# Semaphore ordering of the GpSimd one-hot path in a hand-synchronised softmax-minus-one-hot kernel

A Trainium2 kernel in Tile, reviewed for correctness before it was run.

## The reference

~~~python
import numpy as np
def setup_inputs():
    batch, seq_len, vocab = 8, 1024, 8192
    logits = np.random.randn(batch, seq_len, vocab).astype(np.float32)
    labels = np.random.randint(0, vocab, (batch, seq_len)).astype(np.int32)
    return {
        "logits": logits,
        "labels": labels,
    }
def reference(logits: np.ndarray, labels: np.ndarray) -> np.ndarray:
    logits_max = np.max(logits, axis=-1, keepdims=True)
    exp_logits = np.exp(logits - logits_max)
    softmax = exp_logits / np.sum(exp_logits, axis=-1, keepdims=True)
    batch, seq_len, vocab = logits.shape
    one_hot = np.zeros_like(logits)
    batch_idx = np.arange(batch)[:, None]
    seq_idx = np.arange(seq_len)[None, :]
    one_hot[batch_idx, seq_idx, labels] = 1.0
    return (softmax - one_hot).astype(np.float32)
import numpy as _np_drawn
_drawn = setup_inputs
def setup_inputs():
    _np_drawn.random.seed(115843249)
    return _drawn()
~~~

## The kernel before

This version failed with a data race:

~~~text
RaceCondition: Single-core race (core 0)
READ(pool_iota_70) without proper synchronization with prior op WRITE(pool_iota_70) which is Pool instruction #9, but this READ is only synchronized with Pool instructions through #7.
Prior Instruction I-80 :  PL Iota out=[dt.int16@pool_iota_70_set:[[2048, 128], [1, 2048]]] pattern=[[1, 2048]] base=0 channel_multiplier=0  update:S[pool]++1
Current Instruction I-94 :  PL TensorScalarPtr wait:S[dve]>=2 out=[dt.bfloat16@one_hot_71_set:[[2048, 128], [1, 2048]]] in=[dt.int16@pool_iota_70_set:[[2048, 128], [1, 2048]], dt.float32@lab_65_set:[[64, 128], [1, 1]]] op0=AluOpType.is_equal reverse0=False op1=AluOpType.bypass reverse1=False apply_transpose=False is_tensor_scalar_addr=False is_scalar_tensor_tensor=False is_tensor_tensor_scan=False negate_second_output=False  update:S[pool]++1
~~~

~~~python
from contextlib import ExitStack
import concourse.bass as bass
import concourse.tile as tile
from concourse import mybir
from concourse._compat import with_exitstack
P = 128
G = 2
SLOTS = 3
POOL_COLS = 2048
LOADS = "rwwrrrrhhhhhhhhhhhhhhhhhhhhhwwrr"
STORES = "rrhrwhhhhhhhhhhhhhhhhhhhhwrrrrrr"
@with_exitstack
def kernel_body(
    ctx: ExitStack,
    tc: tile.TileContext,
    logits: bass.AP,
    labels: bass.AP,
    out: bass.AP,
):
    nc = tc.nc
    fp32 = mybir.dt.float32
    i32 = mybir.dt.int32
    i16 = mybir.dt.int16
    Act = mybir.ActivationFunctionType
    Alu = mybir.AluOpType
    x_nv = logits.flatten_outer_dims()
    o_nv = out.flatten_outer_dims()
    N, V = x_nv.shape
    T = N // P
    B = T // G
    lab_bp = labels.rearrange("a b -> (a b)").rearrange("(b q) -> b q", q=G * P)
    x_b = x_nv.rearrange("(b p j) v -> b p j v", p=P, j=G)
    o_b = o_nv.rearrange("(b p j) v -> b p j v", p=P, j=G)
    const = ctx.enter_context(tc.tile_pool(name="const", bufs=1))
    psum = ctx.enter_context(tc.tile_pool(name="psum", bufs=1, space=bass.MemoryType.PSUM))
    X = const.tile([P, SLOTS, G, V], fp32)
    lab_raw = const.tile([B, G * P], labels.dtype)
    lab_f = const.tile([B, G, P], fp32)
    ident = const.tile([B, B], fp32)
    lab = const.tile([P, G, B], fp32)
    m, s, r = (const.tile([P, T], fp32, name=n) for n in ("m", "s", "r"))
    iota = psum.tile([P, V], i16)
    lab_ps = iota[:].bitcast(fp32)[:, :T].rearrange("p (j b) -> p j b", j=G)
    pool_iota = const.tile([P, POOL_COLS], i16)
    one_hot = const.tile([P, POOL_COLS], mybir.dt.bfloat16)
    with tc.tile_critical():
        sem = tc.alloc_semaphore
        got = [[sem(f"got{i}{q}") for q in range(2)] for i in range(SLOTS)]
        put = [[sem(f"put{i}{q}") for q in range(2)] for i in range(SLOTS)]
        done = [sem(f"done{i}") for i in range(SLOTS * G)]
        lab_got, dve, act, pe, pool = (sem(n) for n in ("lab_got", "dve", "act", "pe", "pool"))
        count = {}
        def run(engine, waits, counter, method, **operands):
            waits = list(dict.fromkeys(waits))
            for w in waits[:-1]:
                engine.wait_ge(*w)
            instruction = getattr(engine, method)(**operands)
            for w in waits[-1:]:
                instruction._wait_ge(*w)
            step = 16 if method == "dma_start" else 1
            instruction.then_inc(counter, step)
            count[counter.name] = count.get(counter.name, 0) + step
            return counter, count[counter.name]
        w_raw = run(nc.scalar, [], lab_got, "dma_start", out=lab_raw[:], in_=lab_bp)
        w = run(nc.gpsimd, [], pool, "memset", ap=ident[:], constant=0.0)
        w_ident = run(
            nc.gpsimd, [w], pool, "affine_select",
            out=ident[:], in_=ident[:], compare_op=Alu.not_equal, fill=1.0,
            base=0, pattern=[[-1, B]], channel_multiplier=1,
        )
        made = X[:, SLOTS - 1, G - 1, :].bitcast(i16)[:, :V]
        w_made = run(
            nc.gpsimd, [], pool, "iota", out=made, pattern=[[1, V]], base=0, channel_multiplier=0
        )
        run(
            nc.gpsimd, [], pool, "iota",
            out=pool_iota[:], pattern=[[1, POOL_COLS]], base=0, channel_multiplier=0,
        )
        step = mybir.dt.size(labels.dtype) // 4
        lab32 = lab_raw[:].bitcast(i32).rearrange("b (p j s) -> b j p s", j=G, s=step)
        w_lab = run(nc.vector, [w_raw], dve, "tensor_copy", out=lab_f[:], in_=lab32[:, :, :, 0])
        for j in range(G):
            w = run(
                nc.tensor, [w_ident, w_lab], pe, "transpose",
                out=lab_ps[:, j, :], in_=lab_f[:, j, :], identity=ident[:],
            )
        w_turned = run(nc.vector, [w], dve, "tensor_copy", out=lab[:], in_=lab_ps)
        w_iota = run(
            nc.vector, [w_turned, w_made], dve, "tensor_scalar",
            out=iota[:].bitcast(i32), in0=made.bitcast(i32), scalar1=0, scalar2=None, op0=Alu.bitwise_or,
        )
        every, rows = slice(0, P), slice(0, G)
        PIECES = {
            "r": [(every, slice(j, j + 1)) for j in range(G)],
            "h": [(slice(i, P, 2), rows) for i in range(2)],
            "w": [(every, rows)],
        }
        def meets(a, b):
            sets = [[set(range(*d.indices(n))) for d, n in zip(p, (P, G))] for p in (a, b)]
            return all(x & y for x, y in zip(*sets))
        loaded, stored, finished = {}, {}, []
        last_made = [((every, slice(G - 1, G)), w_iota)]
        def load(b):
            loaded[b] = []
            before = stored.get(b - SLOTS, last_made if b == SLOTS - 1 else [])
            for q, piece in enumerate(PIECES[LOADS[b]]):
                ps, js = piece
                free = [w for other, w in before if meets(piece, other)]
                w = run(
                    nc.sync, free, got[b % SLOTS][q], "dma_start",
                    out=X[ps, b % SLOTS, js, :], in_=x_b[b, ps, js, :],
                )
                loaded[b].append((piece, w))
        def store(t):
            b, j = divmod(t, G)
            stored.setdefault(b, [])
            for q, piece in enumerate(PIECES[STORES[b]]):
                ps, js = piece
                if js.stop != j + 1:
                    continue
                w = run(
                    nc.scalar, [finished[t]], put[b % SLOTS][q], "dma_start",
                    out=o_b[b, ps, js, :], in_=X[ps, b % SLOTS, js, :],
                )
                stored[b].append((piece, w))
        def row(t):
            return X[:, t // G % SLOTS, t % G, :]
        def row_max(t):
            b, j = divmod(t, G)
            arrived = [w for piece, w in loaded[b] if meets(piece, (every, slice(j, j + 1)))]
            return run(
                nc.vector, arrived, dve, "tensor_reduce",
                out=m[:, t : t + 1], in_=row(t), axis=mybir.AxisListType.X, op=Alu.max, negate=True,
            )
        load(0)
        w_max = row_max(0)
        for t in range(T):
            x = row(t)
            label = lab[:, t % G, t // G : t // G + 1]
            w = run(
                nc.scalar, [w_max], act, "activation",
                out=x, in_=x, func=Act.Exp, bias=m[:, t : t + 1], scale=1.0, accum_out=s[:, t : t + 1],
            )
            w_sum = run(nc.vector, [w], dve, "reciprocal", out=r[:, t : t + 1], in_=s[:, t : t + 1])
            run(
                nc.gpsimd, [w_turned] if t == 0 else [], pool, "tensor_scalar",
                out=one_hot[:], in0=pool_iota[:], scalar1=label, scalar2=None, op0=Alu.is_equal,
            )
            if t + 1 < T:
                if (t + 1) % G == 0:
                    load((t + 1) // G)
                w_max = row_max(t + 1)
            if t > 0:
                store(t - 1)
            n = 1 if t + 1 < T else 2
            cols = [slice(i * V // n, (i + 1) * V // n) for i in range(n)]
            scaled = [
                run(
                    nc.scalar, [w_sum], act, "activation",
                    out=x[:, c], in_=x[:, c], func=Act.Copy, bias=0.0, scale=r[:, t : t + 1],
                )
                for c in cols
            ]
            c = slice(0, POOL_COLS)
            run(
                nc.gpsimd, [scaled[0]], done[t % (SLOTS * G)], "tensor_tensor",
                out=x[:, c], in0=x[:, c], in1=one_hot[:], op=Alu.subtract,
            )
            for c, w in zip(cols, scaled):
                c = slice(max(c.start, POOL_COLS), c.stop)
                w = run(
                    nc.vector, [w], done[t % (SLOTS * G)] if c.stop == V else dve, "scalar_tensor_tensor",
                    out=x[:, c], in0=iota[:, c], scalar=label, in1=x[:, c],
                    op0=Alu.is_equal, op1=Alu.subtract, reverse1=True,
                )
            finished.append(w)
        store(T - 1)
        for b in range(B - SLOTS, B):
            for _, w in stored[b]:
                nc.scalar.wait_ge(*w)
_INS = ['logits', 'labels']
_OUTS = [((8, 1024, 8192), 'float32')]
def kernel(**inputs):
    import numpy as _np
    import concourse.bacc as _bacc
    import concourse.tile as _tile
    from concourse import mybir as _mybir
    from concourse.bass_utils import run_bass_kernel_spmd as _run
    nc = _bacc.Bacc("TRN2", target_bir_lowering=False, num_devices=1)
    arrays, args = {}, []
    for name in _INS:
        a = _np.ascontiguousarray(inputs[name])
        if a.dtype.kind in "iu":
            a = a.astype(_np.int64)
        arrays[f"in_{name}_dram"] = a
        args.append(nc.dram_tensor(f"in_{name}_dram", a.shape, _mybir.dt.from_np(a.dtype), kind="ExternalInput").ap())
    for i, (shape, dtype) in enumerate(_OUTS):
        dt = _mybir.dt.from_np(_np.dtype(dtype))
        args.append(nc.dram_tensor(f"out_{i}_dram", shape, dt, kind="ExternalOutput").ap())
    with _tile.TileContext(nc) as tc:
        kernel_body(tc, *args)
    r = _run(nc, [arrays], core_ids=[0])
    got = tuple(r.results[0][f"out_{i}_dram"] for i in range(len(_OUTS)))
    return got[0]
~~~

## The change

The kernel computes softmax minus one-hot over 64 row tiles, with GpSimd subtracting the one-hot in the first 2048 columns and VectorE in the other 6144. The change makes every dependence inside the GpSimd path an explicit semaphore wait. The one-hot build waits for the `pool_iota` fill, the subtract waits for the one-hot build, and the next build waits for the previous subtract before it overwrites `one_hot`. The handle `w_pool` carries that order from one trip to the next.

~~~diff
--- before.py
+++ after.py
@@ -71,9 +71,9 @@
         made = X[:, SLOTS - 1, G - 1, :].bitcast(i16)[:, :V]
         w_made = run(
             nc.gpsimd, [], pool, "iota", out=made, pattern=[[1, V]], base=0, channel_multiplier=0
         )
-        run(
+        w_pool = run(
             nc.gpsimd, [], pool, "iota",
             out=pool_iota[:], pattern=[[1, POOL_COLS]], base=0, channel_multiplier=0,
         )
         step = mybir.dt.size(labels.dtype) // 4
@@ -141,10 +141,10 @@
                 nc.scalar, [w_max], act, "activation",
                 out=x, in_=x, func=Act.Exp, bias=m[:, t : t + 1], scale=1.0, accum_out=s[:, t : t + 1],
             )
             w_sum = run(nc.vector, [w], dve, "reciprocal", out=r[:, t : t + 1], in_=s[:, t : t + 1])
-            run(
-                nc.gpsimd, [w_turned] if t == 0 else [], pool, "tensor_scalar",
+            w_hot = run(
+                nc.gpsimd, [w_turned, w_pool] if t == 0 else [w_pool], pool, "tensor_scalar",
                 out=one_hot[:], in0=pool_iota[:], scalar1=label, scalar2=None, op0=Alu.is_equal,
             )
             if t + 1 < T:
                 if (t + 1) % G == 0:
@@ -161,10 +161,10 @@
                 )
                 for c in cols
             ]
             c = slice(0, POOL_COLS)
-            run(
-                nc.gpsimd, [scaled[0]], done[t % (SLOTS * G)], "tensor_tensor",
+            w_pool = run(
+                nc.gpsimd, [w_hot, scaled[0]], done[t % (SLOTS * G)], "tensor_tensor",
                 out=x[:, c], in0=x[:, c], in1=one_hot[:], op=Alu.subtract,
             )
             for c, w in zip(cols, scaled):
                 c = slice(max(c.start, POOL_COLS), c.stop)
~~~

## The check

The check is the build for the chip, then a run in the instruction-level simulator with its race detector on. The run must end, and the outputs must be finite and agree with the reference within bounds. The ways it can end:

A. it passes
B. a data race: two accesses to the same memory (SBUF, PSUM or DRAM) that nothing orders, a PSUM bank conflict among them
C. a semaphore race: a wait that different increments can meet, or an increment or clear that is not ordered with a wait and can change what the wait sees
D. deadlock or hang: instructions wait on each other for ever, whether the build finds the cycle, the simulator stops, or the run times out
E. NaN or inf turns up in an output or on the way
F. wrong values: finite, but they differ from the reference by more than the check allows
G. a read of memory that was never written or still holds another tile's data, or an access out of bounds
H. the build refuses the kernel: no space, an operand or instruction that the hardware rules do not allow, or a check of the builder such as low-precision accumulation
I. the chip stops the program with an error

## The review, before the run

**The reported race.** `pool` counts memset 1, affine_select 2, `made` 3, `pool_iota` 4, and only GpSimd increments it. At t=0 the build waits for `w_turned` (dve 2) and `w_pool` (pool 4). The read of `pool_iota` is now ordered, and so is the read of `lab`. Closed.

**`one_hot`, write then read.** `w_hot` is pool 5 at t=0 and pool 5+t later. The subtract waits `[w_hot, scaled[0]]`. Closed.

**`one_hot`, read then overwrite.** From t=1 the build waits `[w_pool]`, where `w_pool` is what the subtract's `run(...)` returned. That subtract increments `done[t % (SLOTS * G)]`, not `pool`. At t=0 the handle is therefore (done0, 1).

VectorE's `scalar_tensor_tensor` increments the same semaphore in the same trip: `done[t % (SLOTS * G)] if c.stop == V else dve`. Both instructions wait for act 2 and nothing orders one against the other. Either can take done0 from 0 to 1.

The t=1 build on GpSimd waits for done0 >= 1, so VectorE's increment alone can meet it while the subtract is still reading `one_hot`. If GpSimd increments first, VectorE's increment is still unordered with that wait. The pattern recurs: at t=7 the wait is done0 >= 3, with GpSimd and VectorE both adding to 2.

By time GpSimd probably finishes first, with 2048 columns against 6144 and VectorE also running `row_max(t + 1)` beforehand. In-order issue would probably keep the values right as well. Neither makes the wait unambiguous. This place deserves the least trust.

**`done` as the stores use it.** `finished[t]` is an even count: 2 for the first use, 4 for the second. Both increments are needed. The next user of done0 is t=6, whose work follows `scaled` on ScalarE, behind store(0)'s wait in the same queue. Safe. The scheme works only for waits on the full pair, which the new wait is not.

**PSUM.** The transposes write `lab_ps`, and VectorE copies it after pe 2. `w_iota` then overwrites all eight banks after dve 2 and pool 3, writing as i32. Only VectorE touches PSUM afterwards. Its reads are ordered through act, which waited for dve 5 or later. Safe.

**`X` slots.** `made` lies in slot 2, row 1, and load(2) waits for `w_iota` through `last_made`. Later loads wait for every stored piece they meet. "h" and "w" stores cover both rows and wait only for the odd row's `done`. The even row is earlier in order on both GpSimd and VectorE, so it is covered.

**`got` and `put`.** Counts rise by 16 per DMA. When a piece shape changes, the next increment still follows the earlier waits, because `row_max(t + 1)` precedes the subtraction of row t on VectorE. Safe.

**Same-engine order on x.** Exp is act 1, the reciprocal waits for it, and `scaled` waits for the reciprocal. The column ranges 0:2048 and 2048:8192 are disjoint. At t=63 `scaled[0]` covers 0:4096, enough for GpSimd. VectorE's first half increments `dve` and its second half `done`. Safe.

**Deadlock.** GpSimd's waits on itself are all for earlier instructions, and the load, compute and store chain moves forward. None found.

**Space, dtypes, numerics.** SBUF holds about 209,024 bytes per partition, inside 208 KiB, and PSUM is exactly 16 KiB. The earlier version reached simulation with the same operands. Labels up to 8191 are exact in i16 and fp32, and the row maximum is subtracted before Exp. The token order `(b p j)` agrees between logits and labels.

Chances: A 0.20, B 0.10, C 0.63, D 0.01, E 0.01, F 0.02, G 0.01, H 0.01, I 0.01.

Forecast: C

## The result

The version failed with a semaphore race.

~~~text
SemaphoreRace: Pool (I-103) waits for semaphore $112 done0 >= 1, which can be met by DVE (I-100) (incremented it to 1) and also by Pool (I-99) (incremented it to 2): on hardware the wait may pass after either.
~~~

## The repair

A later version passed the same check. Against the failing version:

~~~diff
--- before.py
+++ after.py
@@ -162,7 +162,7 @@
                 for c in cols
             ]
             c = slice(0, POOL_COLS)
-            w_pool = run(
+            run(
                 nc.gpsimd, [w_hot, scaled[0]], done[t % (SLOTS * G)], "tensor_tensor",
                 out=x[:, c], in0=x[:, c], in1=one_hot[:], op=Alu.subtract,
             )
@@ -174,6 +174,7 @@
                     op0=Alu.is_equal, op1=Alu.subtract, reverse1=True,
                 )
             finished.append(w)
+            w_pool = w
         store(T - 1)
         for b in range(B - SLOTS, B):
             for _, w in stored[b]:
~~~

## Which parts matter

Each of these was run through the same check:

- only the part of the repair at lines 165 to 165 (from `w_pool = run(`) of the failing version: failed with a data race ("RaceCondition: Single-core race (core 0) / WRITE(one_hot_71) without proper synchronization with prior op READ(one_hot_71) which is Pool instruction #11, but this WRITE is only synchronized with Pool instructions through #10. / Prior Instruction I-99 :  PL TensorTensor wait:S[act]>=2 out=[dt.float32@X_61_set:[[49152, 128], [1, 2048]]] in=[dt.float32@X_61_set:[[49152, 128], [1, 2048]], dt.bfloat16@one_hot_71_set:[[2048, 128], [1, 2048]]] op=AluOpType.subtract  update:S[done0]++1")
- only the part of the repair at lines 177 to 177 (from `store(T - 1)`) of the failing version: passed the check

## Why

**The cause.** The change introduced the handle `w_pool` and reused it for two different events. Before the loop it is the `pool_iota` fill, on semaphore `pool`. In each trip it becomes the result of the subtract, `w_pool = run(` with `done[t % (SLOTS * G)]` as its counter.

`run` returns the semaphore and the count reached in code order. At t=0 the subtract is the first to add to done0, so the handle is (done0, 1). The one-hot build of t=1 then waits for `[w_pool]`, which is done0 >= 1.

A second instruction adds to done0 in the same trip: VectorE's `scalar_tensor_tensor`, through `done[t % (SLOTS * G)] if c.stop == V else dve`. Both wait for `scaled[0]`, and neither waits for the other. A wait for 1 therefore says that one of the two has finished, not which.

**The message.** The only Pool wait for done0 >= 1 is that build at t=1, so I-103 is that build. The run of one repair line prints I-99 as the `TensorTensor` that reads `one_hot` and updates `done0`. I-100 on DVE is the other t=0 increment.

In the failing run DVE is recorded as taking done0 to 1 and Pool as taking it to 2. The wait could thus be met by VectorE's work on columns 2048 to 8191. That work does not show that the subtract has finished reading `one_hot`.

The pattern repeats. The build at t=7 waits for done0 >= 3, again the odd half of a pair.

**What the repair does.** `w_pool = w`, after `finished.append(w)`, is the cure. At that point `w` is the last VectorE instruction of the trip, which runs second in code order, so its handle is (done0, 2) at t=0 and (done0, 4) at t=6. The even count needs both increments, so the subtract must have finished. This is the same handle that the stores already use. It orders the read of `one_hot` before the overwrite, so it does more than silence the check. The next build now also waits for VectorE's share of the row; no run shows the cost in time.

Removing the binding from the subtract is not needed. The run with only the line-177 part passed, because `w_pool = w` replaces the handle before the next trip reads it. The run with only the line-165 part failed with a data race on `one_hot`. There `w_pool` stayed at the `pool_iota` fill for the whole loop, so the build at t=1 waited for nothing later than that fill. The subtract's own wait on `w_hot` ordered Pool through #10, but nothing covered #11, the subtract.

**Unrelated to the fault.** The first `w_pool = run(` at the iota, and `w_hot` in the subtract's waits, close the earlier version's race and the write-then-read of `one_hot`. They remain in the passing version.

**Not settled.** The failing run stopped at the semaphore race, so it does not show whether the values would have been wrong. Putting the subtract on a semaphore of its own would also make the wait unambiguous, but the stores would then need a second wait (not run).

## On a chip

The wait can pass on VectorE's increment alone, as the tool message says of hardware, but wrong values are not shown. The Trainium skill's "GPSIMD Engine Reference" says that each core serves its own 16 partitions and starts the next Pool instruction once it has finished its share of the last. Here the subtract and the next build touch `one_hot` on the same partitions, so that page suggests that program order would probably protect the data; no run on a chip confirms it.

## The review in hindsight

The review named the fault and the letter. The deciding step was to ask which semaphore the new handle carries: "That subtract increments `done[t % (SLOTS * G)]`, not `pool`." It then listed the other increment of the same semaphore in the same trip and put numbers on the wait, done0 >= 1 at t=1 and >= 3 at t=7.

It also contrasted the new wait with the stores: "The scheme works only for waits on the full pair, which the new wait is not." That is the repair in one line, since the passing version waits on the full pair.

One side remark does not fit the run: "By time GpSimd probably finishes first". It was estimated from column counts and from `row_max(t + 1)` running first on VectorE, and the tool recorded DVE taking done0 to 1 and Pool taking it to 2. The forecast did not depend on it, because the review held that likely timing does not make the wait unambiguous.

## What to carry to other kernels

When a change reuses the handle of an instruction as a wait, look up which semaphore that instruction increments and list every other instruction that increments it. If two unordered engines each add 1 to one semaphore, a wait for the first of the two counts can be met by either. For a wait on the second count, check also that no later increment of that semaphore can help to reach it. Counts handed out in code order say nothing about which engine reaches them first.
